# A change to a kernel

A Trainium2 kernel in Tile. Each change is traced through the code before it is run; then its result is given, and at the end why.

## The inputs

From the reference program:

~~~python
D_MODEL = 1024
BATCH = 1
SEQ = 256
DEPTH = 2
DEEPNORM_ALPHA = (2.0 * DEPTH) ** 0.25
DEEPNORM_BETA = (8.0 * DEPTH) ** -0.25
LN_EPS = 1e-5
N_ATTN_HEADS = 8
REL_BUCKETS = 32
REL_MAX_DIST = 2048
A_HEADS = 8
A_HEAD_DIM = D_MODEL // 16
A_WIDTH = A_HEADS * A_HEAD_DIM
A_PATTERNS = ((128, 1), (512, 4), (2048, 16))
A_BLOCK = 128
B_HEADS = 4
B_HEAD_DIM = D_MODEL // 8
B_WIDTH = B_HEADS * B_HEAD_DIM
B_CHUNK = 128
B_CONV = 4
AB_AQ = 0
AB_AK = AB_AQ + A_WIDTH
AB_AV = AB_AK + A_WIDTH
AB_BQ = AB_AV + A_WIDTH
AB_BK = AB_BQ + B_WIDTH
AB_BV = AB_BK + B_WIDTH
AB_BO = AB_BV + B_WIDTH
AB_BI = AB_BO + B_WIDTH
AB_BF = AB_BI + B_HEADS
AB_PROJ = AB_BF + B_HEADS
AB_MIX = A_WIDTH + B_WIDTH
C_HEADS = 8
C_GROUPS = 2
C_HPG = C_HEADS // C_GROUPS
C_HEAD_DIM = D_MODEL // 8
C_WIDTH = C_HEADS * C_HEAD_DIM
CMP_BLOCK = 32
CMP_STRIDE = 16
CMP_HIDDEN = 256
SLC_BLOCK = 64
SLC_TOP_N = 16
WIN = 512
C_QBLOCK = 64
C_OFF_KV = C_WIDTH
C_PROJ = C_OFF_GATE + 3 * C_HEADS
CHUNK = 64
def setup_inputs(seed=0):
    out = dict(first_inputs(seed))
    for name, value in second_inputs(seed + 1).items():
        if name != "x":
            out[name + "_2"] = value
    return out
def setup_inputs(seed=0):
    import zlib
    import numpy as np
    out = dict(_drawn_inputs(seed))
    spreads = {}
    factors = {'rel_bias': 4.0,
     'ab_head_norm': 6.595,
     'c_gate_b': 8.0,
     'c_cmp_pos': 3.538,
     'moe_br_g': 6.474,
     'moe_br_e': 8.0,
     'b_gate_2': 4.577,
     'gla_norm_g_2': 7.397,
     'sgu_ln_g_2': 7.342,
     'sgu_ln_b_2': 8.0,
     'sgu_b_2': 7.096}
    for name, (base, spread) in spreads.items():
        noise = np.random.default_rng([zlib.crc32(name.encode()), seed]).standard_normal(out[name].shape)
        drawn = base * np.exp(spread * noise) if base else spread * noise
        out[name] = jnp.asarray(drawn.astype(out[name].dtype))
    for name, factor in factors.items():
        out[name] = (out[name] * factor).astype(out[name].dtype)
    return out
~~~

## The kernel

This version passes the check below. Parts that the changes do not touch are left out, as marked.

~~~python
import math
from contextlib import ExitStack
import numpy as np
import concourse.bacc as _bacc
import concourse.bass as bass
import concourse.tile as _tile
from concourse import mybir
from concourse._compat import with_exitstack
from concourse.bass_utils import run_bass_kernel_spmd
F32 = mybir.dt.float32
F32R = mybir.dt.float32r
F16 = mybir.dt.float16
I32 = mybir.dt.int32
U32 = mybir.dt.uint32
U8 = mybir.dt.uint8
AF = mybir.ActivationFunctionType
OP = mybir.AluOpType
AX = mybir.AxisListType
PSUM = bass.MemoryType.PSUM
DRAM = bass.MemoryType.DRAM
P = 128
T = 256
D = 1024
KD = 8
EPS = 1e-5
ALPHA = 4.0 ** 0.25
NEG = -1.0e30
N_NATIVE = 10
N_AHEAD = 20
G_EARLY = 2
WQ_ENGS = lambda nc: (nc.gpsimd,)
G_MODES = (2, 0, 2, 1)
class Ctx:
    pass
def f32(ap):
    return ap.bitcast(F32)
def load_w(K, src, first=0):
    r = [None, None]
    for h in (first, 1 - first):
        r[h] = K.ring.tile([P, 2048], F32, name="w", tag="w")
        K.nc.sync.dma_start(r[h], src[:, h * 2048:(h + 1) * 2048])
    return r
def load_wk(K, src, first=0):
    return [w.rearrange("p (k c) -> p k c", k=4) for w in load_w(K, src, first)]
def split(K, srcs, shape, eng=None):
    eng = eng or K.nc.vector
    wh = K.spl.tile([P] + list(shape), F32R, name="wh", tag="wh")
    wl = K.spl.tile([P] + list(shape), F32R, name="wl", tag="wl")
    n = shape[0] // len(srcs)
    for i, src in enumerate(srcs):
        s = slice(i * n, (i + 1) * n)
        K.nc.scalar.copy(wh[:, s], src)
        eng.tensor_sub(wl[:, s], src, f32(wh[:, s]))
    return wh, wl
def proj_x(K, xh, xl, w, ncg, evac, engs=(None,)):
    nc = K.nc
    for cg in range(ncg):
        wh, wl = split(K, [v[:, :, cg * P:(cg + 1) * P] for v in w], [KD, P],
                       engs[cg % len(engs)])
        ps = K.ps.tile([P, T], F32, name="px", tag="ps")
        for k in range(KD):
            nc.tensor.matmul(ps, wh[:, k], xh[:, k], start=(k == 0), stop=False)
            nc.tensor.matmul(ps, wh[:, k], xl[:, k], start=False, stop=False)
        for k in range(KD):
            nc.tensor.matmul(ps, wl[:, k], xh[:, k], start=False, stop=(k == KD - 1))
        evac(cg, ps)
def mm_t(K, ps, xh, xl, w, n, order=(0, 2, 4, 6)):
    nc = K.nc
    for k0 in order:
        first, last = k0 == order[0], k0 == order[-1]
        wh, wl = split(K, [w[k0 // 4][:, k0 % 4:k0 % 4 + 2]], [2, n])
        for t in range(2):
# ... lines 73 to 76 left out
            for k in range(k0, k0 + 2):
                nc.tensor.matmul(ps[t], xh[:, k, tt], wl[:, k - k0], start=False,
                                 stop=last and k == k0 + 1)
def proj_t(K, xh, xl, w, n, evac):
    ps = [K.ps.tile([P, n], F32, name=f"pt{t}", tag="ps") for t in range(2)]
    mm_t(K, ps, xh, xl, w, n)
    for t in range(2):
        evac(t, ps[t])
def proj_small(K, xh, xl, w, n, ps):
    nc = K.nc
    wh, wl = split(K, [w], [KD, n])
    for k in range(KD):
        nc.tensor.matmul(ps, wh[:, k], xh[:, k], start=(k == 0), stop=False)
        nc.tensor.matmul(ps, wh[:, k], xl[:, k], start=False, stop=False)
    for k in range(KD):
        nc.tensor.matmul(ps, wl[:, k], xh[:, k], start=False, stop=(k == KD - 1))
def out_proj(K, yh, yl, src, order=(0, 2, 4, 6)):
    nc = K.nc
    ps = []
    for n in range(2):
        w = load_wk(K, src[n], order[0] // 4)
        ps.append([K.ps.tile([P, 512], F32, name=f"po{n}{t}", tag="ps") for t in range(2)])
# ... lines 99 to 111 left out
def rstd_of(K, var, n, nm):
    r = K.small.tile([P, n], F32, name="rs" + nm, tag="rs" + nm)
    K.nc.vector.tensor_scalar_add(r, var, EPS)
    K.nc.gpsimd.tensor_tensor(r, r, K.mhalf[:, :n], OP.pow)
    return r
def ln_core(K, z, t, width=1024):
    nc = K.nc
    nb = width // 512
    st = K.small.tile([P, nb, 6], F32, name="bst", tag=f"bst{nb}")
    for b in range(nb):
        nc.vector.bn_stats(st[:, b], z[:, b * 512:(b + 1) * 512])
    mv = K.small.tile([P, 2], F32, name="bmv", tag="bmv")
    nc.vector.bn_aggr(mv, st)
    r = rstd_of(K, mv[:, 1:2], 1, "ln")
    nmr = K.small.tile([P, 1], F32, name="nmr", tag="nmr")
    nc.vector.scalar_tensor_tensor(nmr, mv[:, 0:1], -1.0, r, op0=OP.mult, op1=OP.mult)
    return r, nmr
def make_xt(K, h, x32=None):
    nc = K.nc
    xh = K.xt.tile([P, KD, T], F32R, name="xh", tag="xh")
    xl = K.xt.tile([P, KD, T], F32R, name="xl", tag="xl")
    for t in range(2):
        tt = slice(t * P, (t + 1) * P)
        for k in range(0, KD, 4):
            pool = K.pa if (k // 4 + t) % 2 else K.psu
            ps = pool.tile([P, 4, P], F32, name="pxt", tag="pa" if pool is K.pa else "psu")
            for j in range(4):
# ... lines 139 to 144 left out
def layer_norm(K, z, gi, need_xt=True, x32=None):
    nc = K.nc
    gb, bb = K.affine(gi)
    for t in range(2):
        st = K.small.tile([P, 2, 6], F32, name="bst", tag="bst2")
        for b in range(2):
            nc.vector.bn_stats(st[:, b], z[:, t, b * 512:(b + 1) * 512])
        mv = K.small.tile([P, 2], F32, name="bmv", tag="bmv")
# ... lines 153 to 155 left out
        for b in range(2):
            bs = slice(b * 512, (b + 1) * 512)
            nc.vector.scalar_tensor_tensor(z[:, t, bs], z[:, t, bs], r, bb[:, bs], op0=OP.mult, op1=OP.add)
    return z, make_xt(K, z, x32) if need_xt else None
def mixer_ab(K, xh, xl, load_consts):
    nc = K.nc
    with ExitStack() as c:
        pool = c.enter_context(K.tc.tile_pool(name="mab", bufs=1))
        wk = c.enter_context(K.tc.tile_pool(name="mabw", bufs=2))
        yh = K.yt.tile([P, KD, T], F32R, name="yh", tag="yh")
        yl = K.yt.tile([P, KD, T], F32R, name="yl", tag="yl")
        wg = K.ring.tile([P, 2048], F32, name="w", tag="w").rearrange("p (k c) -> p k c", c=64)[:, 0:KD]
        nc.sync.dma_start(wg, K.A["ab_wg"])
        gbias = pool.tile([64, 1], F32, name="gbias")
        nc.sync.dma_start(gbias, K.A["ab_gb"])
        cw = pool.tile([P, 8, 4], F32, name="cw")
# ... lines 172 to 174 left out
        pg = K.ps.tile([64, T], F32, name="pg", tag="ps")
        proj_small(K, xh, xl, wg, 64, pg)
        gi = pool.tile([4, T], F32, name="gi")
        gf = pool.tile([4, T], F32, name="gf")
        nc.scalar.activation(gi, pg[0:4], AF.Identity, bias=gbias[0:4])
        nc.scalar.activation(gf, pg[32:36], AF.Identity, bias=gbias[32:36])
        e = pool.tile([4, T], F32, name="ge")
# ... lines 182 to 189 left out
        M = pool.tile([4, T], F32, name="gM")
        r = gi
        sc = pool.tile([4, T], F32, name="gsc")
        em = pool.tile([4, T], F32, name="gem")
        m1 = pool.tile([4, 1], F32, name="gm1")
        for ch in range(2):
            s = slice(ch * P, (ch + 1) * P)
            nc.vector.tensor_tensor_scan(b[:, s], ls[:, s], ls[:, s], 0.0, op0=OP.add, op1=OP.bypass)
            nc.vector.tensor_sub(r[:, s], gi[:, s], b[:, s])
            nc.vector.tensor_tensor_scan(M[:, s], r[:, s], r[:, s], 0.0 if ch == 0 else m1,
                                         op0=OP.max, op1=OP.max)
            if ch == 0:
# ... lines 202 to 205 left out
        cols = pool.tile([P, 2, 12], F32, name="gcols")
        for ch in range(2):
            s = slice(ch * P, (ch + 1) * P)
            pc = K.pa.tile([P, 12], F32, name="pc", tag="pa")
            nc.tensor.transpose(pc[:, 0:4], r[:, s], K.ident[0:4, 0:4])
            nc.tensor.transpose(pc[:, 4:8], em[:, s], K.ident[0:4, 0:4])
            if ch == 1:
                nc.tensor.transpose(pc[:, 8:12], sc[:, s], K.ident[0:4, 0:4])
                nc.vector.tensor_copy(cols[:, ch], pc)
            else:
                nc.vector.tensor_copy(cols[:, ch, 0:8], pc[:, 0:8])
        bqk = K.ring.tile([P, 2048], F32, name="w", tag="w").rearrange("p (h t) -> p h t", t=T)
        def conv(c2, w):
            def evac(cg, ps):
                g = c2 * 4 + cg
                xp = wk.tile([P, T + 3], F32, name="xp", bufs=1)
                nc.vector.memset(xp[:, 0:3], 0.0)
                nc.scalar.copy(xp[:, 3:], ps)
                ac = wk.tile([P, T], F32, name="ac")
                nc.vector.tensor_scalar_mul(ac, xp[:, 0:T], cw[:, g, 0:1])
                for j in range(1, 4):
                    nc.vector.scalar_tensor_tensor(ac, xp[:, j:j + T], cw[:, g, j:j + 1], ac,
                                                   op0=OP.mult, op1=OP.add)
                nc.scalar.activation(bqk[:, g], ac, AF.Silu)
            proj_x(K, xh, xl, w, 4, evac)
        conv(0, wq)
        qT = pool.tile([P, 4, T], F32, name="aqT")
        kT = pool.tile([P, 4, T], F32, name="akT")
        av = pool.tile([P, 2, 512], F32, name="av")
# ... lines 235 to 238 left out
        hg = pool.tile([P, 512], F32, name="hg")
        nc.sync.dma_start(hg, K.A["ab_hg"].to_broadcast([P, 512]))
        bias = K.ring.tile([P, 2048], F32, name="w", tag="w").rearrange("p (h t) -> p h t", t=T)
        nc.sync.dma_start(bias, K.A["biasraw"])
        nc.vector.tensor_add(bias, bias, K.c_mab.unsqueeze(1).to_broadcast([P, 8, T]))
        PT = pool.tile([P, 2, 4, P], F32, name="gPT")
        wkc = pool.tile([P, 4], F32, name="gwk")
        for h in range(4):
            pm = K.pa.tile([P, T], F32, name="pm", tag="pa")
# ... lines 248 to 251 left out
            nm = wk.tile([P, 1], F32, name="wnm")
            nc.vector.tensor_sub(nm, cols[:, 0, h:h + 1], pm[:, 127:128])
            nc.scalar.activation(wkc[:, h:h + 1], nm, AF.Exp)
        bv = pool.tile([P, 2, 4, 130], F32, name="bv")
# ... lines 256 to 260 left out
        ktok = pool.tile([P, 4, P], F32, name="ktok")
        pk = K.pa.tile([P, 4, P], F32, name="pk", tag="pa")
# ... lines 263 to 265 left out
        Cst = pool.tile([P, 4, 130], F32, name="Cst")
        for h in range(4):
            vw = wk.tile([P, 130], F32, name="vw")
            nc.vector.tensor_scalar_mul(vw, bv[:, 0, h], wkc[:, h:h + 1])
            pC = K.pa.tile([P, 130], F32, name="pC", tag="pa")
            nc.tensor.matmul(pC, ktok[:, h], vw, start=True, stop=True)
            nc.scalar.copy(Cst[:, h], pC)
        qs = pool.tile([P, 4, P], F32, name="qs")
        pq = K.pa.tile([P, 4, P], F32, name="pqs", tag="pa")
# ... lines 275 to 277 left out
        hs = pool.tile([P, 2, 4, P], F32, name="hs")
        for ch in range(2):
            s = slice(ch * P, (ch + 1) * P)
            pS = K.pa.tile([P, 4, P], F32, name="pS", tag="pa")
            for h in range(4):
                nc.tensor.matmul(pS[:, h], bqk[:, 4 + h, s], bqk[:, h, s], start=True, stop=True)
            SP = wk.tile([P, 4, P], F32, name="SP", bufs=1)
            nc.vector.scalar_tensor_tensor(SP, pS, scale, PT[:, ch], op0=OP.mult, op1=OP.mult)
            den = wk.tile([P, 4], F32, name="den")
            st = wk.tile([P, 4, 6], F32, name="hst")
            mv = wk.tile([P, 4, 2], F32, name="hmv")
            pn = [K.psu.tile([P, 2, 130], F32, name="pn", tag="psu") for _ in range(2)]
# ... lines 290 to 301 left out
            var = wk.tile([P, 4], F32, name="hvar")
# ... lines 303 to 313 left out
        def attention(hpp):
            PTs = []
            for i in range(2):
                q = slice(64 * i, 64 * i + 64)
                PTa = wk.tile([P, 2, 2, T], F32, name="PTa")
                PTs.append(PTa)
                for t in range(2):
                    nk = P * (t + 1)
                    tt = slice(t * P, (t + 1) * P)
                    ps = K.psu.tile([P, 2, nk], F32, name="pl", tag="psu")
# ... lines 324 to 326 left out
                    s = wk.tile([P, 2, nk], F32, name="sl", tag=f"sl{t}", bufs=3)
                    softmax_rows(K, wk, s, ps, bias[:, 4 * hpp + i:4 * hpp + i + 3:2, T - nk:], 2)
                    pt = K.pa.tile([P, 2, t + 1, P], F32, name="ptr", tag="pa")
# ... lines 330 to 333 left out
            for a in range(2):
                hp = 2 * hpp + a
                po = K.pa.tile([P, T], F32, name="po", tag="pa")
# ... lines 337 to 345 left out
        def gated():
            bo = pool.tile([P, 2, 512], F32, name="bo")
            w = load_wk(K, K.A["ab_w"][6])
            proj_t(K, xh, xl, w, 512, lambda t, ps: nc.scalar.activation(bo[:, t], ps, AF.Sigmoid))
            for ch in range(2):
# ... lines 351 to 354 left out
                py = K.ps.tile([P, 4, P], F32, name="py", tag="ps")
# ... lines 356 to 363 left out
def softmax_rows(K, wk, s, ps, bias, n, gate=None):
    nc = K.nc
    nc.vector.tensor_add(s, ps, bias)
    nm = wk.tile([P, n], F32, name="nm", tag=f"nm{n}")
    sm = wk.tile([P, n], F32, name="sm", tag=f"sm{n}")
# ... lines 369 to 376 left out
def mixer_c(K, xh, xl):
    nc, A = K.nc, K.A
    with ExitStack() as c:
        pool = c.enter_context(K.tc.tile_pool(name="mc", bufs=1))
        wk = c.enter_context(K.tc.tile_pool(name="mcw", bufs=2))
        yh = K.yt.tile([P, KD, T], F32R, name="yh", tag="yh")
        yl = K.yt.tile([P, KD, T], F32R, name="yl", tag="yl")
        def sm(shape, name, dt=F32):
            return pool.tile([P] + list(shape), dt, name=name)
# ... lines 386 to 398 left out
        gb = pool.tile([24, 1], F32, name="gbc")
        nc.sync.dma_start(gb, A["c_gb"])
        wg = K.ring.tile([P, 2048], F32, name="w", tag="w")[:, 0:192].rearrange("p (k c) -> p k c", c=24)
        nc.sync.dma_start(wg, A["c_wg"])
        gt = sm([2, 24], "gt")
        pg = K.ps.tile([24, T], F32, name="pgc", tag="ps")
        proj_small(K, xh, xl, wg, 24, pg)
        gT = pool.tile([24, T], F32, name="gT")
        nc.scalar.activation(gT, pg, AF.Sigmoid, bias=gb)
        pgt = K.pa.tile([P, 2, 24], F32, name="pgt", tag="pa")
# ... lines 409 to 412 left out
        def q_proj(b):
            w = load_wk(K, A["c_w"][b])
            proj_x(K, xh, xl, w, 4, lambda cg, ps: nc.scalar.mul(qT[:, 4 * b + cg], ps, P ** -0.5))
# ... lines 416 to 429 left out
        for kd in range(2):
# ... lines 431 to 437 left out
            ph = K.ps.tile([P, T], F32, name="ph", tag="ps")
            for b in range(4):
                w1 = K.ring.tile([P, 2048], F32, name="w", tag="w")
                nc.sync.dma_start(w1, A["c_w1"][kd, b])
                w1 = w1.rearrange("p (c n) -> p c n", c=8)
                for j in range(8):
                    q = 32 * (j % 4)
                    nc.tensor.matmul(ph[q:q + 32], tp[:, 8 * b + j], w1[:, j],
                                     start=(b == 0 and j < 4), stop=(b == 3 and j >= 4))
            part = wk.tile([P, T], F32, name="part", bufs=1)
            nc.scalar.copy(part, ph)
            for cc in range(2):
                pq = K.ps.tile([P, 32], F32, name="pq", tag="ps")
                nc.tensor.matmul(pq, part[:, cc * P:(cc + 1) * P], K.c_qsum, start=True, stop=True)
                nc.scalar.activation(hid[:, kd, cc], pq, AF.Gelu_apprx_tanh)
        pk = K.ps.tile([P, 32], F32, name="pkc", tag="ps")
# ... lines 454 to 462 left out
        pv = K.ps.tile([P, 2, P], F32, name="pvc", tag="ps")
# ... lines 464 to 468 left out
        def scores(h):
            g = h // 4
            PTa = wk.tile([P, 2, 2, T], F32, name="PTa", bufs=3)
            for t in range(2):
                nk = P * (t + 1)
                tt = slice(t * P, (t + 1) * P)
                ps = K.psu.tile([P, 2, nk], F32, name="pl", tag="psu")
                for b in range(2):
                    nc.tensor.matmul(ps[:, b], qT[:, h, tt], kT[:, b, g, 0:nk], start=True, stop=True)
                s = wk.tile([P, 2, nk], F32, name="sl", tag=f"sl{t}", bufs=3)
                softmax_rows(K, wk, s, ps, bias[:, h, T - nk:].unsqueeze(1).to_broadcast([P, 2, nk]), 2,
                             gt[:, t, 8 + h:17 + h:8])
                pt = K.pa.tile([P, 2, t + 1, P], F32, name="ptr", tag="pa")
                for b in range(2):
                    for kt in range(t + 1):
                        nc.tensor.transpose(pt[:, b, kt], s[:, b, kt * P:(kt + 1) * P], K.ident)
                nc.scalar.copy(PTa[:, :, 0:t + 1, tt], pt)
            return PTa
        def mix(h, PTa):
            g, j = h // 4, h % 4
            po = K.ps.tile([P, T], F32, name="po", tag="ps")
            r = slice(32 * j, 32 * j + 32)
            for b in range(2):
                e = slice(g * P, (g + 1) * P)
                nc.tensor.matmul(po, v[:, 0, b, e], PTa[:, b, 0], start=(b == 0), stop=False)
                nc.tensor.matmul(po[:, P:], v[:, 1, b, e], PTa[:, b, 1, P:], start=False, stop=False)
            nc.tensor.matmul(po, vc[r, g], pcT[r, g], start=False, stop=True)
            nc.scalar.copy(yh[:, h], po)
            nc.vector.tensor_sub(yl[:, h], po, f32(yh[:, h]))
        pcT = sm([2, T], "pcT")
        def compressed(g):
            for t in range(2):
                tt = slice(t * P, (t + 1) * P)
                ps = K.ps.tile([P, 4, 16], F32, name="plc", tag="ps")
# ... lines 503 to 505 left out
                s = wk.tile([P, 4, 16], F32, name="slc")
                nc.vector.tensor_add(s, ps, cb[:, t, 4 * g:4 * g + 4])
                mx = wk.tile([P, 4], F32, name="mxc")
# ... lines 509 to 516 left out
                pc = wk.tile([P, 4, 32], F32, name="pc")
                nc.vector.memset(pc[:, :, 16:32], 0.0)
                nc.vector.tensor_mul(pc[:, :, 0:16], s, mx.unsqueeze(2).to_broadcast([P, 4, 16]))
                pt = K.pa.tile([P, P], F32, name="ptc", tag="pa")
# ... lines 521 to 530 left out
MORE = 8
TURNS = (2, 4, 6, 8, 10, 12, 13, 14)
def moe(K, l, xh, xl):
    nc, A, tc = K.nc, K.A, K.tc
    with ExitStack() as c:
        mp = c.enter_context(tc.tile_pool(name="moe", bufs=1))
        mw = c.enter_context(tc.tile_pool(name="moew", bufs=2))
        more = c.enter_context(tc.tile_pool(name="more", bufs=MORE))
        turn = [0]
        def page():
            turn[0] += 1
            if turn[0] % 15 in TURNS:
                return more.tile([P, 2048], F32, name="wm")
            return K.ring.tile([P, 2048], F32, name="w", tag="w")
        def sm(shape, name, dt=F32):
            return mp.tile([P] + list(shape), dt, name=name)
        wr = K.ring.tile([P, 2048], F32, name="w", tag="w")[:, 0:160].rearrange("p (k c) -> p k c", c=20)
        nc.sync.dma_start(wr, A["moe_wr"][l])
        br = mp.tile([20, 1], F32, name="br")
        nc.sync.dma_start(br, A["moe_br"][l])
        pr = K.ps.tile([20, T], F32, name="pr", tag="ps")
        proj_small(K, xh, xl, wr, 20, pr)
        lgT = mp.tile([20, T], F32, name="lgT")
        nc.scalar.activation(lgT, pr, AF.Identity, bias=br)
        lg = sm([2, 20], "lg")
        plg = K.pa.tile([P, 2, 20], F32, name="plg2", tag="pa")
# ... lines 557 to 559 left out
        xth = [K.spl.tile([P, D], F32R, name="xth", tag="wh") for _ in range(2)]
        xtl = [K.spl.tile([P, D], F32R, name="xtl", tag="wl") for _ in range(2)]
# ... lines 562 to 614 left out
        pp = K.ps.tile([P, 3, 16], F32, name="pp", tag="ps")
# ... lines 616 to 633 left out
        nun = mp.tile([1, 1], I32, name="nun")
        nc.vector.tensor_copy(nun, ends[0:1, 15:16])
        def slots(first, name):
            v = sm([2, 16], "v" + name)
            ok = sm([2, 16], "ok" + name)
            base = K.c_e64 if first else beg
            for t in range(2):
                if first:
                    nc.vector.scalar_tensor_tensor(v[:, t], pos[:, t], 1.0, base, op0=OP.add, op1=OP.add)
                    nc.vector.tensor_scalar(ok[:, t], pos[:, t], 63.5, None, OP.is_le)
                else:
                    nc.vector.scalar_tensor_tensor(v[:, t], base, 64.0, pos[:, t], op0=OP.mult, op1=OP.add)
                    nc.vector.tensor_scalar_add(v[:, t], v[:, t], -63.0)
                    nc.vector.tensor_scalar(ok[:, t], pos[:, t], 63.5, None, OP.is_ge)
            nc.vector.tensor_mul(v, v, ok)
            s = sm([2, 2], "s" + name)
            q = sm([2, 16], "q" + name)
            for k in range(2):
                nc.vector.tensor_mul(q, v, mk[:, k])
                nc.vector.tensor_reduce(s[:, k], q, AX.X, OP.add)
            nc.vector.tensor_scalar_add(s, s, -1.0)
            return s
        iota = sm([1024], "iota", F16)
        nc.gpsimd.iota(iota, pattern=[[1, 1024]], base=0, channel_multiplier=0,
                       allow_small_or_imprecise_dtypes=True)
        def dispatch(s, g):
            io = iota[:, g * T:(g + 1) * T]
            sel = K.spl.tile([P, 2, T], F32R, name="sel", tag="wh")
            for t in range(2):
                nc.vector.tensor_scalar(sel[:, t], io, s[:, 0, t:t + 1], None, OP.is_equal)
                nc.vector.scalar_tensor_tensor(sel[:, t], io, s[:, 1, t:t + 1], f32(sel[:, t]),
                                               op0=OP.is_equal, op1=OP.add)
            xc = K.xt.tile([P, KD, T], F32, name="xc", tag="xl" if g % 2 else "xh")
            for k in range(0, KD, 2):
                ps = K.psu.tile([P, 2, T], F32, name="pxc", tag="psu")
                for j in range(2):
                    dd = slice((k + j) * P, (k + j + 1) * P)
                    for t in range(2):
                        nc.tensor.matmul(ps[:, j], xth[t][:, dd], sel[:, t], start=(t == 0), stop=False)
                        nc.tensor.matmul(ps[:, j], xtl[t][:, dd], sel[:, t], start=False, stop=(t == 1))
                if k % 4:
                    nc.vector.tensor_copy(xc[:, k:k + 2], ps)
                else:
                    nc.scalar.copy(xc[:, k:k + 2], ps)
            sgt = mw.tile([P, 2, T], F32, name="sgt")
            for t in range(2):
                sgs = K.spl.tile([P, 2, T], F32, name="sg", tag="wl")
                for i in range(2):
                    nc.vector.tensor_scalar(sgs[:, i], io, s[:, i, t:t + 1], w[:, i, t:t + 1],
                                            op0=OP.is_equal, op1=OP.mult)
                nc.vector.tensor_add(sgs[:, 0], sgs[:, 0], sgs[:, 1])
                ps = K.pa.tile([P, 2, P], F32, name="psg", tag="pa")
                for q in range(2):
                    nc.tensor.transpose(ps[:, q], sgs[:, 0, q * P:(q + 1) * P], K.ident)
                nc.scalar.copy(sgt[:, :, t * P:(t + 1) * P], ps)
            return xc, sgt
        def pair(xc, c0, sel_t, load):
            gu = []
            for m in ("moe_wg", "moe_wu"):
                ps = K.ps.tile([P, 512], F32, name="p" + m, tag="ps")
                for h in range(2):
                    wt = [load(m, e, h).rearrange("p (k c) -> p k c", k=4) for e in range(2)]
                    for k in range(4):
                        for e in range(2):
                            cc = slice(64 * e, 64 * e + 64)
                            nc.tensor.matmul(ps[cc], xc[:, 4 * h + k, c0 + 64 * e:c0 + 64 * e + 64], wt[e][:, k],
                                             start=(h + k == 0), stop=(h == 1 and k == 3))
                gu.append(ps)
            hh = mw.tile([P, 512], F32, name="hh")
            nc.scalar.activation(hh, gu[0], AF.Silu)
            nc.vector.tensor_mul(hh, gu[1], hh)
            pt = K.pa.tile([P, 4, P], F32, name="pht", tag="pa")
            for k in range(4):
                nc.tensor.transpose(pt[:, k], hh[:, k * P:(k + 1) * P], K.ident)
            ht = mw.tile([P, 4, P], F32, name="ht")
            nc.scalar.copy(ht, pt)
            py = [K.ps.tile([P, 512], F32, name=f"py{n}", tag="ps") for n in range(2)]
            for h in range(2):
                wt = [load("moe_wd", e, h).rearrange("p (k c) -> p k c", k=2) for e in range(2)]
                for n in range(2):
                    for k in range(2):
                        for e in range(2):
                            cc = slice(64 * e, 64 * e + 64)
                            nc.tensor.matmul(py[n][cc], ht[:, 2 * h + k, cc],
                                             wt[e][:, k, n * 512:(n + 1) * 512],
                                             start=(h + k == 0), stop=(h == 1 and k == 1))
            y = mw.tile([P, 2, 512], F32, name="ysl", bufs=1)
            for n in range(2):
                nc.scalar.copy(y[:, n], py[n])
            for t in range(2):
                for n in range(2):
                    ps = K.ps.tile([P, 512], F32, name="psc", tag="ps")
                    nc.tensor.matmul(ps, sel_t[:, t * P:(t + 1) * P], y[:, n], start=True, stop=True)
                    hs = K.h[:, t, n * 512:(n + 1) * 512]
                    nc.vector.tensor_add(hs, hs, ps)
        sl = slots(True, "a")
        quarter = [dispatch(sl, 0)]
        for t in range(2):
            nc.vector.tensor_scalar_mul(K.h[:, t], K.h[:, t], ALPHA)
        for p in range(8):
            def load(m, e, h, p=p):
                wt = page()
                nc.sync.dma_start(wt, A[m][l, 2 * p + e, :, h * 2048:(h + 1) * 2048])
                return wt
            pair(quarter[p // 2][0], (p % 2) * P, quarter[p // 2][1][:, p % 2], load)
            if p % 2 == 0 and p < 6:
                quarter.append(dispatch(sl, p // 2 + 1))
        so = slots(False, "b")
        rows = sm([2, 8], "rows", U32)
        c1 = sm([8, 16], "c1")
        c2 = sm([8, 16], "c2")
# ... lines 745 to 751 left out
        for h in range(2):
            nc.vector.tensor_scalar(c2[:, 0, 0:8], eu, 256.0, float(l * 16 * 256 + h), op0=OP.mult, op1=OP.add)
            nc.vector.tensor_scalar(rows[:, h], c2[:, 0, 0:8], K.c_p2, None, OP.add)
        rv = nc.values_load(nun[0:1, 0:1], min_val=0, max_val=7,
                            skip_runtime_bounds_check_because="at most 512 / 64 - 1 units overflow")
        with tc.If(rv > 0):
            for j in range(4):
                with ExitStack() as ic:
                    if j:
                        ic.enter_context(tc.If(rv > 2 * j))
                    if j % 2 == 0:
                        xo, sgo = dispatch(so, j // 2)
                    def load(m, e, h, j=j):
                        wt = page()
                        u = 2 * j + e
                        nc.gpsimd.indirect_dma_start(
                            out=wt, out_offset=None, in_=A[m].rearrange("l e p (h c) -> (l e p h) c", h=2),
                            in_offset=bass.IndirectOffsetOnAxis(ap=rows[:, h, u:u + 1], axis=0))
                        return wt
                    pair(xo, (j % 2) * P, sgo[:, j % 2], load)
def mixer_g(K, l, xh, xl):
    nc, A = K.nc, K.A
    with ExitStack() as c:
        pool = c.enter_context(K.tc.tile_pool(name=f"mg{l}", bufs=1))
        wk = c.enter_context(K.tc.tile_pool(name=f"mgw{l}", bufs=2))
        yh = K.yt.tile([P, KD, T], F32R, name="yh", tag="yh")
        yl = K.yt.tile([P, KD, T], F32R, name="yl", tag="yl")
        def sm(shape, name, dt=F32, p=P):
            return pool.tile([p] + list(shape), dt, name=name)
# ... lines 781 to 784 left out
        wa = K.ring.tile([P, 2048], F32, name="w", tag="w")[:, 0:256].rearrange("p (k c) -> p k c", c=32)
        nc.sync.dma_start(wa, A["g_wa"][l])
        gn = sm([P], "gn")
        nc.sync.dma_start(gn, A["g_gn"][l].to_broadcast([P, P]))
        sl = sm([2, 512], "sln")
        nc.sync.dma_start(sl[:, 0], A["g_sln"][l, 0:1].to_broadcast([P, 512]))
        nc.sync.dma_start(sl[:, 1], A["g_sln"][l, 1:2].to_broadcast([P, 512]))
        ws = sm([4, P], "ws")
        nc.sync.dma_start(ws, A["g_ws"][l])
# ... lines 794 to 797 left out
        lf = wk.tile([P, 7, P], F32, name="lf", bufs=1)
        nc.sync.dma_start(lf, A["g_lm"])
        nc.vector.tensor_copy(lm, lf)
        pa = K.ps.tile([32, T], F32, name="pa", tag="ps")
# ... lines 802 to 805 left out
        for j in range(2):
            pl = K.ps.tile([P, T], F32, name="plg", tag="ps")
# ... lines 808 to 822 left out
        def evac(cg, ps):
            if cg < 2:
                nc.scalar.mul(qT[:, cg], ps, 0.125)
            else:
                nc.scalar.copy(kT[:, cg - 2], ps)
        proj_x(K, xh, xl, w, 4, evac)
# ... lines 829 to 834 left out
        at = [sm([2, 2, P], f"at{i}") for i in range(2)]
# ... lines 836 to 841 left out
        def scores(q, k, i):
            ps = K.pa.tile([P, 2, 2, P], F32, name="pga", tag="pa")
            r = slice(64 * i, 64 * i + 64)
            for t in range(2):
                for j in range(2):
                    tt = slice(t * P, (t + 1) * P)
                    nc.tensor.matmul(ps[:, t, j], k[r, j, tt], q[r, j, tt], start=True, stop=True)
            return ps
# ... lines 850 to 853 left out
        for lv in range(8):
            m = 1 << lv
            ee = wk.tile([P, 2, T], F32, name="ee")
            def halves(x):
                x = x.rearrange("p j t -> p (j t)").rearrange("p (n a m) -> p n a m", a=2, m=m)
                return x[:, :, 0], x[:, :, 1]
# ... lines 860 to 868 left out
            for i in range(2):
# ... lines 870 to 874 left out
                else:
                    ps = K.pa.tile([P, 2, P], F32, name="pgo", tag="pa")
# ... lines 877 to 883 left out
        for t in range(2):
            r, nmr = ln_core(K, vg[:, t], t, 512)
            nc.scalar.activation(vg[:, t], vg[:, t], AF.Identity, bias=nmr, scale=r)
            nc.vector.tensor_mul(vg[:, t], vg[:, t], sl[:, 0])
            nc.vector.tensor_add(vg[:, t], vg[:, t], sl[:, 1])
            ps = K.pa.tile([P, 4, P], F32, name="psv", tag="pa")
            for g in range(4):
# ... lines 891 to 896 left out
            py = K.pa.tile([P, 4, P], F32, name="py", tag="pa")
# ... lines 898 to 901 left out
        on = sm([2, 4, P], "on")
        for t in range(2):
            po = K.pa.tile([P, 4, P], F32, name="pgov", tag="pa")
# ... lines 905 to 910 left out
            ss = wk.tile([P, 4], F32, name="gss")
            jk = wk.tile([P, P], F32, name="gjk")
# ... lines 913 to 923 left out
        for t in range(2):
            nc.vector.tensor_mul(sr[:, t], sr[:, t], on[:, t])
            tt = slice(t * P, (t + 1) * P)
            py = K.pa.tile([P, 4, P], F32, name="py", tag="pa")
# ... lines 928 to 932 left out
NTOP = [16, 8, 5, 4, 3, 2, 2, 2] + [1] * 8
OFFS = [sum(NTOP[:i]) for i in range(16)]
NCAND = sum(NTOP)
TG = 16
NG = T // TG
def peer(K, l, xh, xl, x32, n_native, n_ahead):
    nc, A, tc = K.nc, K.A, K.tc
    NB = P // 2
    with ExitStack() as c:
        pa = c.enter_context(tc.tile_pool(name=f"pe{l}", bufs=1))
        hpool = c.enter_context(tc.tile_pool(name=f"peh{l}", bufs=n_ahead))
        dp = c.enter_context(tc.tile_pool(name=f"ped{l}", bufs=1, space=DRAM))
        gd = dp.tile([NG, P, P * TG], F32, name="gd")
        pick = pa.tile([P, 3, T], F32, name="pick")
        H = {}
        def u_phase(b):
            w = K.ring.tile([P, 2048], F32, name="w", tag="w")
            nc.sync.dma_start(w, A["p_u"][l, b])
            w = w.rearrange("p (b k e) -> p b k e", b=2, k=KD)
            ps = K.psu.tile([P, 2, T], F32, name="pH", tag="psu")
            for j in range(2):
                if b < n_native:
                    for k in range(KD):
                        nc.tensor.matmul(ps[:, j], w[:, j, k], x32[:, k], start=(k == 0), stop=(k == KD - 1))
                else:
                    wh, wl = split(K, [w[:, j]], [KD, P])
                    for k in range(KD):
# ... lines 960 to 963 left out
            H[b] = hpool.tile([P, 2, T], F32, name="H", tag="H")
            nc.scalar.activation(H[b], ps, AF.Gelu)
        G = {}
        def gates(grp, mode, pc):
            t0, q0 = 8 * grp, 8 * grp % TG
            if q0 == 0:
                G["st"] = pc.tile([P, P, TG], F32, name="st")
            st = G["st"]
            o1 = K.spl.tile([P, 8, P], F32, name="o1", tag="wh")
            o2 = K.spl.tile([P, 8, P], F32, name="o2", tag="wl")
# ... lines 974 to 977 left out
            for q in range(2):
                pool = K.ps if grp >= G_EARLY else K.pa
                ps = pool.tile([P, 4, P], F32, name="pG", tag="ps" if grp >= G_EARLY else "pa")
                for j in range(4 * q, 4 * q + 4):
                    i1, i2, g = (pick[:, n, t0 + j:t0 + j + 1] for n in range(3))
                    if mode < 2:
                        nc.gpsimd.tensor_scalar(o2[:, j], K.c_i128, i2, None, OP.is_equal)
                    if mode > 0:
                        nc.vector.tensor_scalar(o1[:, j], K.c_i128, i1, g, op0=OP.is_equal, op1=OP.mult)
                    else:
                        nc.scalar.activation(o1[:, j], K.c_i128, AF.Abs, bias=i1, scale=-1.0)
                        nc.scalar.activation(o1[:, j], o1[:, j], AF.Relu, bias=g, scale=-2.0)
# ... lines 990 to 993 left out
        with tc.tile_pool(name=f"peb{l}", bufs=1) as pb, tc.tile_pool(name=f"pebw{l}", bufs=1) as pw, \
                tc.tile_pool(name=f"pec{l}", bufs=2) as pc:
            kT = pb.tile([P, 2, P], F32, name="kT")
            nc.sync.dma_start(kT, A["p_k"][l])
            S = [K.ring.tile([P, 2048], F32, name="w", tag="w").rearrange("p (f n) -> p f n", n=P)
                 for _ in range(2)]
            for ch in range(4):
                w = load_wk(K, A["p_wq"][l, ch])
                ps = [K.pa.tile([P, 4, P], F32, name=f"pss{t}", tag="pa") for t in range(2)]
                def evac(cg, pq):
                    qT = pw.tile([P, T], F32, name="pqT", bufs=4)
                    nc.scalar.copy(qT, pq)
                    for t in range(2):
                        nc.tensor.matmul(ps[t][:, cg], qT[:, t * P:(t + 1) * P], kT[:, cg % 2],
                                         start=True, stop=True)
# ... lines 1009 to 1011 left out
            V = pb.tile([P, 2, 2, 8, 16], F32, name="V")
            I = pb.tile([P, 2, 2, 8, 16], U32, name="I")
            IF = pb.tile([P, 2, 2, 8, 16], F32, name="IF")
            def top16(src, v, i):
                nc.vector.max(v[:, 0:8], src)
                nc.vector.max_index(i[:, 0:8], v[:, 0:8], src)
                nc.vector.match_replace(src, v[:, 0:8], src, -3.0e38)
                nc.vector.max(v[:, 8:16], src)
                nc.vector.max_index(i[:, 8:16], v[:, 8:16], src)
            for t in range(2):
# ... lines 1022 to 1025 left out
                cand = pw.tile([P, 8, NCAND], F32, name="cand")
                for r in range(9):
                    o, n = OFFS[r], NTOP[r]
                    if r < 8:
                        nc.vector.tensor_add(cand[:, :, o:o + n], V[:, t, 1, :, 0:n],
                                             V[:, t, 0, :, r:r + 1].to_broadcast([P, 8, n]))
                    else:
                        nc.vector.tensor_add(cand[:, :, o:o + 8], V[:, t, 0, :, 8:16],
                                             V[:, t, 1, :, 0:1].to_broadcast([P, 8, 8]))
                sc = pw.tile([P, 8, 16], F32, name="sc")
                po = pw.tile([P, 8, 16], U32, name="po")
                for h in range(8):
                    top16(cand[:, h], sc[:, h], po[:, h])
                pf = pw.tile([P, 8, 16], F32, name="pf")
                nc.vector.tensor_copy(pf, po)
                g = pw.tile([P, 8, 16], F32, name="pg")
                sg = pw.tile([P, 8], F32, name="psg")
# ... lines 1043 to 1047 left out
                d1 = pw.tile([P, 8, 15], F32, name="d1")
# ... lines 1049 to 1051 left out
                d2 = pw.tile([P, 8, 15], F32, name="d2")
                nc.vector.tensor_sub(d2, IF[:, t, 1, :, 1:16], IF[:, t, 1, :, 0:15])
                def steps(rank, thr, d, out, first):
                    for hh in range(2):
                        hs = slice(4 * hh, 4 * hh + 4)
                        q = pw.tile([P, 64, 15], F32, name="q15")
                        nc.vector.tensor_tensor(q, thr.unsqueeze(1).to_broadcast([P, 64, 15]),
                                                rank[:, hs].rearrange("p h k -> p (h k)").unsqueeze(2)
                                                .to_broadcast([P, 64, 15]), OP.is_le)
                        q4 = q.rearrange("p (h k) r -> p h k r", h=4)
                        nc.vector.tensor_mul(q4, q4, d[:, hs].unsqueeze(2).to_broadcast([P, 4, 16, 15]))
                        nc.vector.tensor_reduce(out[:, hs], q4, AX.X, OP.add)
                i1 = pw.tile([P, 8, 16], F32, name="i1")
                i2 = pw.tile([P, 8, 16], F32, name="i2")
                steps(pf, K.c_offs, d1, i1, None)
                f0 = pw.tile([P, 8], F32, name="f0")
                nc.vector.tensor_scalar_mul(f0, IF[:, t, 0, :, 0], 64.0)
                nc.vector.tensor_add(i1, i1, f0.unsqueeze(2).to_broadcast([P, 8, 16]))
                ii = pw.tile([P, 8, 16], I32, name="ii")
                im = pw.tile([P, 8, 16], I32, name="im")
# ... lines 1072 to 1079 left out
                pp = K.pa.tile([P, 3, P], F32, name="ppk", tag="pa")
# ... lines 1081 to 1090 left out
        with tc.tile_pool(name=f"pev{l}", bufs=2) as pv:
            acc = [[K.ps.tile([P, 512], F32, name=f"acc{t}{n}", tag="ps") for n in range(2)] for t in range(2)]
            for b in range(NB):
                if b % 4 == 0:
                    gt = pv.tile([P, NG, 8 * TG], F32, name="gt")
                    nc.sync.dma_start(gt, gd[:, :, b * 2 * TG:(b + 4) * 2 * TG].rearrange("g p c -> p g c"))
                w = K.ring.tile([P, 2048], F32, name="w", tag="w")
# ... lines 1098 to 1103 left out
                ah = pv.tile([P, 2, T], F32R, name="ah")
                al = pv.tile([P, 2, T], F32R, name="al")
                nc.scalar.copy(ah, a)
                nc.vector.tensor_sub(al, a, f32(ah))
                for j in range(2):
                    vh, vl = split(K, [w[:, j * D:(j + 1) * D]], [D])
                    first, last = b + j == 0, b == NB - 1 and j == 1
                    for t in range(2):
                        tt = slice(t * P, (t + 1) * P)
# ... lines 1113 to 1123 left out
def np32(a):
    return np.ascontiguousarray(np.asarray(a), dtype=np.float32)
def lay_w(w, n=512):
    w = np32(w)
    N = w.shape[1]
    return np.ascontiguousarray(
        w.reshape(KD, P, N // n, n).transpose(2, 1, 0, 3)).reshape(N // n, P, KD * n)
def lay_rows(a):
    return np.ascontiguousarray(a.reshape(2, P, -1).transpose(1, 0, 2))
def cols_of(v):
    return np.ascontiguousarray(np32(v).reshape(-1, P).T)
def buckets():
    n = np.arange(256)
    nf = np.maximum(n, 1).astype(np.float32)
    large = 16 + (np.log(nf / np.float32(16)) / np.float32(math.log(2048 / 16))
                  * np.float32(16)).astype(np.int32)
    return np.where(n < 16, n, np.minimum(large, 31))
def const_table():
# ... lines 1142 to 1158 left out
    c["iota"] = np.tile(np.arange(16), (P, 1))
    c["e64"] = np.tile(64 * np.arange(16), (P, 1))
    c["qsum"] = np.tile(np.eye(32), (4, 1))
    c["i128"] = np.tile(np.arange(P), (P, 1))
    c["ntop"] = np.tile(np.array(NTOP[:15]), (P, 1))
    c["offs"] = np.tile(np.array(OFFS[1:]), (P, 1))
    c["p2"] = 2 * np.arange(P)[:, None]
    return c
def prepare(I):
    A = {}
# ... lines 1169 to 1193 left out
    for l in range(2):
        aff.append((np32(I["ln1_g_2"])[l], np32(I["ln1_b_2"])[l]))
        aff.append((np32(I["ln2_g_2"])[l], np32(I["ln2_b_2"])[l]))
    A["affR"] = np.stack([np.stack([g, b]) for g, b in aff])
    w = np32(I["c_w_in"])[0]
# ... lines 1199 to 1218 left out
        A[k] = np.ascontiguousarray(v.reshape(2, 16, kk, P, -1).transpose(0, 1, 3, 2, 4)).reshape(2, 16, P, 4096)
# ... lines 1220 to 1249 left out
def tile_model(ctx, tc, A, out, stop=None, tap=None):
    nc = tc.nc
    K = Ctx()
    K.nc, K.tc, K.A = nc, tc, A
    cp = ctx.enter_context(tc.tile_pool(name="const", bufs=1))
    K.small = ctx.enter_context(tc.tile_pool(name="small", bufs=2))
    K.hp = ctx.enter_context(tc.tile_pool(name="hp", bufs=1))
    K.xt = ctx.enter_context(tc.tile_pool(name="xt", bufs=1))
    K.ring = ctx.enter_context(tc.tile_pool(name="ring", bufs=7))
    K.spl = ctx.enter_context(tc.tile_pool(name="spl", bufs=4))
    K.ps = ctx.enter_context(tc.tile_pool(name="ps", bufs=4, space=PSUM))
    K.pa = ctx.enter_context(tc.tile_pool(name="pa", bufs=2, space=PSUM))
    K.psu = ctx.enter_context(tc.tile_pool(name="psu", bufs=2, space=PSUM))
    K.h = K.hp.tile([P, 2, D], F32, name="h", tag="h")
    xin = K.ring.tile([P, 2048], F32, name="w", tag="w").rearrange("p (k t) -> p k t", t=T)
    nc.sync.dma_start(xin, A["xT"])
    ct = const_table()
    cst = cp.tile([P, sum(v.shape[1] for v in ct.values())], F32, name="cst")
# ... lines 1268 to 1271 left out
    K.ident = K.c_ident
    K.mhalf = cp.tile([P, 16], F32, name="mhalf")
    nc.vector.memset(K.mhalf, -0.5)
    def affine(i):
        gb = K.ring.tile([P, 2048], F32, name="w", tag="w").rearrange("p (a d) -> p a d", d=D)
        nc.sync.dma_start(gb[:, 0], A["affR"][i, 0:1].to_broadcast([P, D]))
        nc.sync.dma_start(gb[:, 1], A["affR"][i, 1:2].to_broadcast([P, D]))
        return gb[:, 0], gb[:, 1]
    K.affine = affine
    xh = K.xt.tile([P, KD, T], F32R, name="xh", tag="xh")
    xl = K.xt.tile([P, KD, T], F32R, name="xl", tag="xl")
# ... lines 1283 to 1285 left out
    def resid(ps):
        for t in range(2):
            for n in range(2):
                nc.vector.scalar_tensor_tensor(K.h[:, t, n * 512:(n + 1) * 512],
                                               K.h[:, t, n * 512:(n + 1) * 512], ALPHA, ps[n][t],
                                               op0=OP.mult, op1=OP.add)
    def done(name):
        if stop == name:
            nc.sync.dma_start(out, K.h)
            return True
        return False
    with tc.tile_pool(name="yt0", bufs=1) as K.yt:
# ... lines 1298 to 1300 left out
    K.h, (xh, xl) = layer_norm(K, K.h, 0)
# ... lines 1302 to 1304 left out
    K.h, (xh, xl) = layer_norm(K, K.h, 1)
    if done("h0b"):
        return
    with tc.tile_pool(name="yt1", bufs=1) as K.yt:
# ... lines 1309 to 1311 left out
    K.h, (xh, xl) = layer_norm(K, K.h, 2)
# ... lines 1313 to 1315 left out
    K.h, _ = layer_norm(K, K.h, 3, need_xt=False)
    if done("h1b"):
        return
    K.h, (xh, xl) = layer_norm(K, K.h, 4)
    if done("hin"):
        return
    for l in range(2):
        with tc.tile_pool(name=f"yg{l}", bufs=1) as K.yt:
# ... lines 1324 to 1326 left out
        with tc.tile_pool(name=f"x32{l}", bufs=1) as xp:
            x32 = xp.tile([P, KD, T], F32, name="x32f")
# ... lines 1329 to 1332 left out
        K.h, xs = layer_norm(K, K.h, 6 + 2 * l, need_xt=(l == 0))
# ... lines 1334 to 1338 left out
def build(nc, A, stop=None):
    aps = {n: nc.dram_tensor(n, a.shape, mybir.dt.from_np(a.dtype), kind="ExternalInput").ap()
           for n, a in A.items()}
    out = nc.dram_tensor("out", (P, 2, D), F32, kind="ExternalOutput").ap()
    with _tile.TileContext(nc) as tc:
        tile_model(tc, aps, out, stop)
def kernel(**I):
    A = prepare(I)
    nc = _bacc.Bacc("TRN2", target_bir_lowering=False, num_devices=1)
    build(nc, A)
    r = run_bass_kernel_spmd(nc, [A], core_ids=[0])
    o = np.asarray(r.results[0]["out"])
    return np.ascontiguousarray(o.transpose(1, 0, 2)).reshape(1, T, D)
~~~

## The check

Each version is built for the chip and then run in the instruction-level simulator with its race detector on. The run must end, and the outputs must be finite and agree with the reference within bounds. A version can fail by a data race, a semaphore race, a deadlock, NaN or inf, wrong values, a read of memory that it has not written, or a refusal by the build. The simulator fills memory that was never written with NaN and refuses most reads of bytes that still belong to an earlier tile. Tile gives a tile its slot at its first write; tiles of one tag take their slots in the order in which the code first writes them, while other ready work may be reordered; a deadlock over slots is found when the kernel is built. The race detector takes semaphore waits and drains, with what follows from them, as order. Queue order serves between TensorE's matmuls and transposes, except in the row-tile case below; on another engine it does not order a compute instruction's write after an earlier compute instruction's read, whatever the distance. It also counts as data races, when nothing orders them, two engines on one PSUM bank and 32-partition quadrant, reads included; two matmuls from different row tiles of one tiling mode into one bank and quadrant; and two Pool instructions in which different Q7 cores both read or both write the same 16 partitions, the cores being counted from each operand's start partition. A wait on an engine's compute instruction covers its earlier compute instructions. Most reads of SBUF or PSUM bytes last written under another tensor's name are refused, padding included.

## Change 1, to the kernel above

~~~diff
--- before.py
+++ after.py
@@ -529,6 +529,7 @@
             mix(h, scores(h))
     return yh, yl
 MORE = 8
+OVER = 5
 TURNS = (2, 4, 6, 8, 10, 12, 13, 14)
 def moe(K, l, xh, xl):
     nc, A, tc = K.nc, K.A, K.tc
@@ -730,14 +731,6 @@
         quarter = [dispatch(sl, 0)]
         for t in range(2):
             nc.vector.tensor_scalar_mul(K.h[:, t], K.h[:, t], ALPHA)
-        for p in range(8):
-            def load(m, e, h, p=p):
-                wt = page()
-                nc.sync.dma_start(wt, A[m][l, 2 * p + e, :, h * 2048:(h + 1) * 2048])
-                return wt
-            pair(quarter[p // 2][0], (p % 2) * P, quarter[p // 2][1][:, p % 2], load)
-            if p % 2 == 0 and p < 6:
-                quarter.append(dispatch(sl, p // 2 + 1))
         so = slots(False, "b")
         rows = sm([2, 8], "rows", U32)
         c1 = sm([8, 16], "c1")
@@ -754,21 +747,32 @@
             nc.vector.tensor_scalar(rows[:, h], c2[:, 0, 0:8], K.c_p2, None, OP.add)
         rv = nc.values_load(nun[0:1, 0:1], min_val=0, max_val=7,
                             skip_runtime_bounds_check_because="at most 512 / 64 - 1 units overflow")
-        with tc.If(rv > 0):
-            for j in range(4):
-                with ExitStack() as ic:
-                    if j:
-                        ic.enter_context(tc.If(rv > 2 * j))
-                    if j % 2 == 0:
-                        xo, sgo = dispatch(so, j // 2)
-                    def load(m, e, h, j=j):
-                        wt = page()
-                        u = 2 * j + e
-                        nc.gpsimd.indirect_dma_start(
-                            out=wt, out_offset=None, in_=A[m].rearrange("l e p (h c) -> (l e p h) c", h=2),
-                            in_offset=bass.IndirectOffsetOnAxis(ap=rows[:, h, u:u + 1], axis=0))
-                        return wt
-                    pair(xo, (j % 2) * P, sgo[:, j % 2], load)
+        def overflow():
+            with tc.If(rv > 0):
+                for j in range(4):
+                    with ExitStack() as ic:
+                        if j:
+                            ic.enter_context(tc.If(rv > 2 * j))
+                        if j % 2 == 0:
+                            xo, sgo = dispatch(so, j // 2)
+                        def load(m, e, h, j=j):
+                            wt = page()
+                            u = 2 * j + e
+                            nc.gpsimd.indirect_dma_start(
+                                out=wt, out_offset=None, in_=A[m].rearrange("l e p (h c) -> (l e p h) c", h=2),
+                                in_offset=bass.IndirectOffsetOnAxis(ap=rows[:, h, u:u + 1], axis=0))
+                            return wt
+                        pair(xo, (j % 2) * P, sgo[:, j % 2], load)
+        for p in range(8):
+            def load(m, e, h, p=p):
+                wt = page()
+                nc.sync.dma_start(wt, A[m][l, 2 * p + e, :, h * 2048:(h + 1) * 2048])
+                return wt
+            pair(quarter[p // 2][0], (p % 2) * P, quarter[p // 2][1][:, p % 2], load)
+            if p % 2 == 0 and p < 6:
+                quarter.append(dispatch(sl, p // 2 + 1))
+            if p == OVER:
+                overflow()
 def mixer_g(K, l, xh, xl):
     nc, A = K.nc, K.A
     with ExitStack() as c:
~~~

### Trace

1. Hunks in order.
 - Hunk 1 adds the Python constant `OVER = 5`. It touches no buffer.
 - Hunk 2 removes the eight-trip expert loop from before `so = slots(False, "b")`. The slot arithmetic, `rows`, `c1`, `c2` and `values_load` now come before the first `pair`.
 - Hunk 3 wraps the overflow `tc.If` in `overflow()` and puts the expert loop after it, with `if p == OVER: overflow()` at the end of a trip. It moves first writes in tags `xh`, `xl` (pool `K.xt`, bufs=1), `sgt`, `hh`, `ht` (pool `mw`, bufs=2), `ysl` (bufs=1), `wh`/`wl` (`K.spl`, bufs=4), `w`, `wm`, and the PSUM tags `ps`, `pa`, `psu`.

2. Names and operands. `overflow` closes over `rv`, `so`, `rows`, `dispatch`, `pair` and `page`, all bound before the loop calls it. Inside it, `def load(m, e, h, j=j)` is local to `overflow`, so the loop's own `load` is not rebound. `xo, sgo` are assigned at j=0 and j=2 and kept as locals of `overflow` for j=1 and j=3. Every operand shape is unchanged. Python raises nothing here.

3. Does the earlier slot arithmetic read something that the expert loop used to produce? `slots(False, "b")` reads `pos`, `beg`, `mk`; `nun` is copied from `ends` before `slots` is defined. `pair` writes `hh`, `ht`, `y` and `K.h`, and `dispatch` writes `sel`, `xc`, `sgt`, `sgs`. None of these is an input of the printed lines of that arithmetic. Lines 745 to 751 are left out, so their inputs are not judged. The named tiles `vb`, `okb`, `sb`, `qb` live in `mp` under their own tags, so they take nobody's slot.

4. Does the order of sums into `K.h` change the result? `hs = K.h[...]` is updated by `tensor_add(hs, hs, ps)` in each `pair`. The overflow's sums now fall between those of p=5 and p=6. The scaling by `ALPHA` still precedes all of them. Only the rounding order changes, which closes the question of values. The adds form a chain, though: p=6's adds read `K.h` as the overflow's adds left it.

5. Which tiles are live when `overflow()` is called? The loop by hand:
 - Before the loop: `quarter[0]` from `dispatch(sl, 0)`, g=0, so `xc` has tag `xh`.
 - p=0: `pair` uses `quarter[0]`; then `dispatch(sl, 1)` takes tag `xl`.
 - p=1: uses `quarter[0]` for the last time.
 - p=2: uses `quarter[1]`; then `dispatch(sl, 2)` takes tag `xh`, whose holder's last reader was p=1.
 - p=3: last use of `quarter[1]`.
 - p=4: uses `quarter[2]`; then, as 4 % 2 == 0 and 4 < 6, `dispatch(sl, 3)` takes tag `xl`, whose holder's last reader was p=3.
 - p=5: last use of `quarter[2]`; then `overflow()`.
 - p=6 and p=7: `quarter[p // 2]` is `quarter[3]`.
 At the call the `xh` tile is finished, and the `xl` tile of `quarter[3]` still has both of its readers to come.

6. Overflow j=0: `dispatch(so, 0)` has g=0, so `xc` wants tag `xh`. The holder is `quarter[2]`, last read by p=5's `nc.tensor.matmul(ps[cc], xc[:, 4 * h + k, ...])`, earlier in the code. That slot becomes free. For `sgt` (bufs=2) the order is q0, q1, q2, q3, so0; so0 takes q2's slot, last read by p=5's `psc` matmul. It also becomes free. Trips j=0 and j=1 can be placed.

7. Overflow j=2: `dispatch(so, 1)` has g=1, and `tag="xl" if g % 2 else "xh"` gives `xl`. `K.xt` is `bufs=1`, so there is one slot, held by `quarter[3]`'s `xc`. Its release depends on all its accessors, among them the matmuls of p=6 and p=7, which the code issues after `overflow()` returns. So the first write, `nc.vector.tensor_copy(xc[:, k:k + 2], ps)` or its scalar twin, needs a release that comes later.

8. Can those readers be scheduled ahead of the overflow, opening the slot? Three lines say no.
 - The block sits in `with tc.If(rv > 0)`, scheduled as a discrete unit, so p=6 cannot slip in between j=1 and j=2.
 - p=6's gate matmuls first write `ps = K.ps.tile([P, 512], ...)` in tag `ps`. Tiles of one tag are first written in code order, so this comes after the `ps` tiles of j=2 and j=3, and j=2's `gu` tiles are computed from the very `xc` that waits.
 - The weight pages of p=6 and p=7 likewise follow the overflow's in tag `w`.
 The wait is a cycle: so1's `xc` waits for p=7's matmuls, these wait for `ps` tiles ordered after j=2's, and j=2's matmuls read so1's `xc`.

9. Does the run-time value of `rv` save it? The slot allocation is made at build, with all four j traced, whatever `rv` will be. With `rv` zero the block would be skipped on the chip, but it must still be built.

10. The same place in `sgt`: so1 takes the slot of q3 (order q0, q1, q2, q3, so0, so1, two slots). q3 is last read by p=7's `sel_t` matmul, after the overflow. This is a second wait of the same form, so the failure does not rest on `xl` alone.

11. The other tags. `xth` and `xtl` hold two of four slots in `wh` and `wl`, and are read by every `dispatch`, the last now at j=2; `sel` and `sg` rotate over the other two and each is finished within its `dispatch`. `hh`, `ht`, `ysl` and the PSUM tiles are consumed within one `pair`. The `page()` counter runs in call order, and each page is consumed inside its `pair`. No further live tile crosses the call.

12. Weighing. Races and wrong values would need a built program. Step 7's wait holds on every schedule because of step 8, and step 10 repeats it. The forecast is that the build finds a deadlock over the slot of tag `xl`, where the overflow's second dispatch waits for readers at p=6 and p=7.

Verdict before the run: it deadlocks (chance of passing: 4 in 100).

### Result

The version deadlocked.

~~~text
DeadlockException: Deadlock detected!
Tile sgt_2645 (needed by I-2598, BassTileConditionalBlock from kernel.py::751) is waiting for a slot of tag 'sgt' (without tag= or offset=, a tile's tag is its name) of pool 'moew' (bufs=2); only 1 of that tag's slots is held (by sgt_2480), but this control-flow block can't start until as many are free as its body uses.
If the tiles on a line above must be live at the same time, raise bufs= for their tag or give some of them another tag.
  line 1352, in kernel: build(nc, A)
  line 1347, in build: with _tile.TileContext(nc) as tc:
~~~

## Trying a fix

Step 10 found the `sgt` wait: pool `moew`, bufs=2, `sgt_2480` is the last quarter's tile, and `sgt_2645` belongs to block I-2598, which needs both slots. Step 7's `xl` wait is its twin. The repair supplies a third `sgt` slot, keeps overflow off `xl`, and offsets space with `MORE`.

~~~diff
--- before.py
+++ after.py
@@ -529,5 +529,5 @@
             mix(h, scores(h))
     return yh, yl
-MORE = 8
+MORE = 7
 OVER = 5
 TURNS = (2, 4, 6, 8, 10, 12, 13, 14)
@@ -665,5 +665,5 @@
                 nc.vector.scalar_tensor_tensor(sel[:, t], io, s[:, 1, t:t + 1], f32(sel[:, t]),
                                                op0=OP.is_equal, op1=OP.add)
-            xc = K.xt.tile([P, KD, T], F32, name="xc", tag="xl" if g % 2 else "xh")
+            xc = K.xt.tile([P, KD, T], F32, name="xc", tag="xl" if s is sl and g % 2 else "xh")
             for k in range(0, KD, 2):
                 ps = K.psu.tile([P, 2, T], F32, name="pxc", tag="psu")
@@ -677,5 +677,5 @@
                 else:
                     nc.scalar.copy(xc[:, k:k + 2], ps)
-            sgt = mw.tile([P, 2, T], F32, name="sgt")
+            sgt = mw.tile([P, 2, T], F32, name="sgt", bufs=3)
             for t in range(2):
                 sgs = K.spl.tile([P, 2, T], F32, name="sg", tag="wl")
~~~

With `quarter[3]` holding one of three `sgt` slots, the block finds two free. Both overflow dispatches use `xh`: `quarter[2]` leaves it after p=5, and the second waits only for j=1, earlier in the block. The third slot costs 2 KiB per partition and `MORE = 7` returns 8 KiB. Fewer `wm` pages still cover the two that each step holds. The remaining risk is a block-start demand on another tag that this message hid. Chance of passing: 83 in 100.

The patched version passed the check.

The run confirms that the build orders every instruction and the check passes, though nothing was run on a chip. The patch cures the fault and keeps the overflow after p=5. It gives up one `wm` page; whether `MORE = 7` was needed, and whether the `xl` line was, no run tested alone. The fixed `xh` suits `OVER = 5`: with `OVER = 3`, `quarter[2]` would still hold it.

## Why change 1 failed

The rule comes from the message: a control-flow block "can't start until as many are free as its body uses". The outer `with tc.If(rv > 0)` is such a block, so its demand is counted at its start and not only at each inner first write. Tiles that the body does not use, and whose readers follow the block in an order that cannot be turned round, must leave it that many slots. The passing kernel was protected because its whole eight-trip loop stood before the `tc.If`.

On a chip. The build stops while the instructions are being ordered, so no program exists and nothing reaches a chip.

The trace in hindsight. The verdict of a deadlock was right, but step 12 is false in the tag: it forecast `xl`, and the message names `sgt`. Steps 5 and 10 decided it: `quarter[3]` is live at the call, and its `sgt` is last read by p=7's `sel_t` matmul.

Step 6 is false in "Trips j=0 and j=1 can be placed": the message stops the block as a whole, so none of its trips starts. Step 8 is inexact where it puts the weight pages of p=6 and p=7 in tag `w`: `page()` sends those whose turn is in `TURNS` to `wm`; its cycle through `ps` does not need them. Step 10 misplaces the wait in "so1 takes the slot of q3": the block already waits before so0.

The `xl` wait of step 7 is not in the message, and no run showed it as a separate failure. The patched version removes both waits at once, so its pass does not tell them apart. The result settles step 9: the build failed before `rv` had any value.

To carry over. When a `tc.If` block is moved in front of later readers of rotating tiles, count for each tag the slots its body uses and those that tiles it does not use still hold for readers after the block. The block needs its slots free before it starts, not only at each inner first write.
